# A change to a kernel

A Trainium2 kernel in Tile. Each change is traced through the code before it is run; then its result is given, and at the end why.

## The inputs

From the reference program:

~~~python
D_MODEL = 1024
BATCH = 1
SEQ = 256
DEPTH = 1
MIX_WIDTH = D_MODEL
MLA_WIDTH = MIX_WIDTH // 2
RET_WIDTH = MIX_WIDTH - MLA_WIDTH
MLA_HEADS = 4
MLA_NOPE_DIM = 128
MLA_ROPE_DIM = 64
MLA_QK_DIM = MLA_NOPE_DIM + MLA_ROPE_DIM
MLA_V_DIM = MLA_WIDTH // MLA_HEADS
MLA_Q_RANK = 256
MLA_KV_RANK = 128
Q_BLOCK = 128
RET_HEADS = 4
RET_HEAD_DIM = RET_WIDTH // RET_HEADS
RET_CHUNK = 128
MEM_TOKENS = 256
CROSS_HEADS = 4
CROSS_HEAD_DIM = D_MODEL // CROSS_HEADS
N_GROUPS = 4
EXPERTS_PER_GROUP = 8
N_EXPERTS = N_GROUPS * EXPERTS_PER_GROUP
TOP_K = 2
EXPERT_FF = 256
ROPE_BASE = 10000.0
EPS = 1e-6
NEG_INF = -1e30
IN_SPLITS = (MLA_Q_RANK, MLA_KV_RANK, MLA_ROPE_DIM, RET_WIDTH, RET_WIDTH, RET_WIDTH, RET_WIDTH)
IN_COLS = sum(IN_SPLITS)
DEPTH_2 = 2
HEAD_DIM = 64
FOX_HEADS = 8
FOX_WIDTH = FOX_HEADS * HEAD_DIM
POOL_GROUPS = 4
POOL_WINDOWS = (2, 4, 8, 16)
POOL_WIDTH = D_MODEL - FOX_WIDTH
POOL_GROUP_DIM = POOL_WIDTH // POOL_GROUPS
RWKV_HEADS = D_MODEL // HEAD_DIM
def setup_inputs(seed=0):
    out = dict(first_inputs(seed))
    for name, value in second_inputs(seed + 1).items():
        if name != "x":
            out[name + "_2"] = value
    return out
def setup_inputs(seed=0):
    import zlib
    import numpy as np
    out = dict(_drawn_inputs(seed))
    spreads = {}
    factors = {'mla_q_norm_g': 7.082,
     'mla_kv_norm_g': 8.0,
     'mla_q_qk_g': 8.0,
     'mla_k_qk_g': 8.0,
     'ret_gn_g': 13.815,
     'cross_norm_g': 8.0,
     'mem_norm_g': 4.01,
     'cross_q_qk_g': 4.271,
     'cross_k_qk_g': 4.673,
     'hy_f_bias_2': 21.808,
     'hy_q_gain_2': 118.944,
     'hy_k_gain_2': 123.4,
     'rw_k_k_2': 200.0,
     'rw_ln_b_2': 200.0,
     'moe_norm_g': 8.0,
     'router_b_group': 8.0,
     'router_b_expert': 8.0,
     'ffn_norm_2': 3.246,
     'hy_pool_scale_2': 33.063,
     'rw_w0_2': 3.654,
     'rw_w1_2': 8.0,
     'rw_w2_2': 8.0,
     'rw_a0_2': 2.776,
     'rw_a1_2': 3.354,
     'rw_a2_2': 3.321,
     'rw_k_a_2': 20.662,
     'rw_r_k_2': 2.979,
     'rw_ln_w_2': 44.842}
    for name, (base, spread) in spreads.items():
        noise = np.random.default_rng([zlib.crc32(name.encode()), seed]).standard_normal(out[name].shape)
        drawn = base * np.exp(spread * noise) if base else spread * noise
        out[name] = __import__('jax').numpy.asarray(drawn.astype(out[name].dtype))
    for name, factor in factors.items():
        out[name] = (out[name] * factor).astype(out[name].dtype)
    return out
~~~

## The kernel

This version passes the check below. Parts that the changes do not touch are left out, as marked.

~~~python
import math
from contextlib import ExitStack, contextmanager
from itertools import chain
import numpy as np
import concourse.bass as bass
import concourse.tile as tile
from concourse import mybir
F32 = mybir.dt.float32
F32R = mybir.dt.float32r
I32 = mybir.dt.int32
U32 = mybir.dt.uint32
AF = mybir.ActivationFunctionType
ALU = mybir.AluOpType
AX = mybir.AxisListType
PSUM = bass.MemoryType.PSUM
P = 128
D = 1024
T = 256
NEG = -1e30
EPS = 1e-6
NRAW = 5
# ... lines 22 to 31 stand in the diff
    f32 = np.float32
    i = np.arange(P)
    causal = np.where(i[None, :] <= i[:, None], 0.0, NEG)
    inv = [np.power(10000.0, -np.arange(n, dtype=np.float64) / n).astype(f32) for n in (32, 64)]
    c["base"] = np.concatenate([np.eye(P), causal, np.tile(np.concatenate(inv)[None, :], (P, 1))], axis=1).astype(f32)
    j, t = np.arange(P)[:, None], np.arange(T)[None, :]
    ret = []
    for h in range(4):
        lg = math.log1p(-(2.0 ** (-5 - h)))
        ret.append(np.where(t >= j, np.exp((t - j) * lg) * (128 ** -0.5), 0.0))
# ... lines 42 to 45 left out
    tt = np.arange(T)
# ... lines 47 to 87 left out
def pack(inp):
# ... lines 89 to 92 left out
    g, u, d = (np.asarray(inp[f"expert_w_{n}"])[0] for n in ("gate", "up", "down"))
# ... lines 94 to 102 left out
class Feat:
    def __init__(self, b, nk, tag, bufs, pool=None):
        self.h = []
        for k in range(0, nk, 4):
            n = min(4, nk - k)
            self.h.append(
                [
                    (pool or b.pp).tile([P, n * T], F32R, tag=tag if tag == "k4" else f"{tag}{s}", bufs=bufs or 2, name=b.nm(tag)).rearrange("p (k c) -> p k c", k=n)
                    for s in range(2)
                ]
            )
    def k(self, k, lo=0, hi=T):
        return [self.h[k // 4][s][:, k % 4, lo:hi] for s in range(2)]
    def blk(self, k, n, lo=0, hi=T):
        return [self.h[k // 4][s][:, k % 4 : k % 4 + n, lo:hi] for s in range(2)]
# ... lines 118 to 120 left out
    def k(self, k, lo=0, hi=T):
        return [self.h[k // 4][:, k % 4, s, lo:hi] for s in range(2)]
# ... lines 123 to 126 left out
        self.f, self.k0 = f, k0
    def k(self, k, lo=0, hi=T):
        return self.f.k(self.k0 + k, lo, hi)
class Norm:
# ... lines 131 to 134 left out
    def half(self, c):
        b = self.b
        for i in range(2 * c, 2 * c + 2):
# ... lines 138 to 141 left out
            for k in range(2):
                f1, f2 = self.f.k(2 * i + k)
                src = ps[:, k * T : (k + 1) * T]
# ... lines 145 to 147 left out
        self.last = i_.ins, j_.ins
# ... lines 149 to 164 left out
class Block:
    def __init__(self, ctx, tc, I, C, out, dbg=None, phases="ABCDEFG"):
        self.ctx, self.tc, self.nc, self.I, self.C, self.out = ctx, tc, tc.nc, I, C, out
# ... lines 168 to 170 left out
        self.wp = e(tc.tile_pool(name="wp", bufs=1))
# ... lines 172 to 176 left out
        self.n2, self.n4, self.nf, self.nw, self.sw = 8, 4, 4, 3, 1024
# ... lines 178 to 182 left out
        if "A" in phases or "B" in phases:
            with tc.tile_pool(name="pM", bufs=1, reuse_waits="tile") as self.pm:
                if "A" in phases:
                    self.n2, self.nw, self.sw = 6, 4, 512
                    with tc.tile_pool(name="pA", bufs=1, reuse_waits="tile") as self.pp:
                        x = self.phase_a(x, "B" in phases)
                    self.dump("xA", x)
                if "B" in phases:
# ... lines 191 to 195 left out
                    with tc.tile_pool(name="pB", bufs=1, reuse_waits="tile") as self.pp:
# ... lines 197 to 199 left out
        if "C" in phases:
# ... lines 201 to 203 left out
            with tc.tile_pool(name="pC", bufs=1, reuse_waits="tile") as self.pp:
# ... lines 205 to 211 left out
        self.n2, self.nf, self.nw, self.sw = 8, 4, 3, 1024
        for l, (a, b) in enumerate(("DE", "FG")):
            self.ffn_pool = None
            if a in phases:
                with tc.tile_pool(name="p" + a, bufs=1, reuse_waits="tile") as self.pp:
# ... lines 217 to 231 left out
    def right(self, name):
        return self.tc.tile_pool(name=name, bufs=1, side="right", reuse_waits="tile")
    def nm(self, s="t"):
        self.n += 1
        return f"{s}_{self.n}"
    def t(self, shape, tag, bufs=1, dt=F32):
        pool = self.small if shape[-1] * (shape[1] if len(shape) > 2 else 1) <= 32 else self.side or self.pp
        return pool.tile(list(shape), dt, tag=tag, bufs=bufs, name=self.nm(tag))
    def s2(self, n, p=P):
        return self.pp.tile([P, 512], F32, tag="s2", bufs=self.n2, name=self.nm("s2"))[:p, :n]
    def s4(self, n, p=P):
        return self.pp.tile([P, 1024], F32, tag="s4", bufs=self.n4, name=self.nm("s4"))[:p, :n]
    def psa(self, w=512):
        return self.pa.tile([P, 512], F32, tag="acc", name=self.nm("acc"))[:, :w]
    def psb(self, w=512, p=P):
        return self.pb.tile([P, 512], F32, tag="ps", name=self.nm("ps"))[:p, :w]
# ... lines 248 to 253 left out
    def mm(self, out, lhsT, rhs, start, stop):
        return self.nc.tensor.matmul(out, lhsT, rhs, start=start, stop=stop, skip_group_check=True)
    def mm3(self, out, a, b, start, stop):
        self.mm(out, a[0], b[0], start, False)
        self.mm(out, a[0], b[1], False, False)
        self.mm(out, a[1], b[0], False, stop)
    def tr(self, out, in_):
        k = in_.shape[0]
        self.nc.tensor.transpose(out, in_, self.ident[:k, :k])
    def act(self, out, in_, func=AF.Copy, **kw):
        self.nc.scalar.activation(out, in_, func, **kw)
    def tt(self, out, a, b, op):
        self.nc.vector.tensor_tensor(out, a, b, op)
    def stt(self, out, a, s, b, op0=ALU.mult, op1=ALU.mult):
        self.nc.vector.scalar_tensor_tensor(out, a, s, b, op0, op1)
    def ts(self, out, a, s1, s2=None, op0=ALU.mult, op1=None):
# ... lines 270 to 281 left out
    def split(self, src, tag="f", bufs=2):
        shape = list(src.shape)
# ... lines 284 to 291 left out
    def split_to(self, a, b, src, sub=None):
        i = self.nc.scalar.copy(a, src)
        j = (sub or self.nc.vector).tensor_tensor(b, src, a.bitcast(F32), ALU.subtract)
        self.last_split = i.ins, j.ins
    @contextmanager
    def behind(self, *ins):
        with ExitStack() as s:
            for i in ins:
                s.enter_context(self.tc.issue_after(i))
            yield
# ... lines 302 to 305 left out
    def wchunk(self, w, k0, nk, c0, ncol):
        if (k0, nk, c0, ncol) in self.early:
            return self.early.pop((k0, nk, c0, ncol))
        r = self.wp.tile([P, CW], F32, tag="w", bufs=NRAW, name=self.nm("w"))
        r = r[:, : nk * ncol].rearrange("p (k c) -> p k c", k=nk)
        ins = self.nc.sync.dma_start(r, w[k0 * P : (k0 + nk) * P, c0 : c0 + ncol].rearrange("(k p) c -> p k c", p=P))
        if self.ahead < 18:
            with self.behind(ins.ins):
                self.load_experts(1)
        return r
    def wsplit(self, r):
        nk, ncol = r.shape[1], r.shape[2]
        step = max(1, self.sw // ncol)
        out = []
        for k0 in range(0, nk, step):
            n = min(step, nk - k0)
            w = max(self.sw, ncol)
            ab = [
                (self.sp or self.pp).tile([P, w], F32R, tag=f"w{s}", bufs=self.nw, name=self.nm("ws"))[: r.shape[0], : n * ncol].rearrange("p (k c) -> p k c", k=n)
                for s in (1, 2)
            ]
            self.split_to(*ab, r[:, k0 : k0 + n, :], self.sub)
            out += [[ab[0][:, j, :], ab[1][:, j, :]] for j in range(n)]
        return out
    def lin_tm_g(self, f, w, c0, ncol, nk, evac, ts=(0, 1)):
        ps = {t: self.psa(ncol) for t in ts}
        step = min(nk, CW // ncol)
        for k0 in range(0, nk, step):
            kk = min(step, nk - k0)
            w12 = self.held.get((k0, c0)) or self.wsplit(self.wchunk(w, k0, kk, c0, ncol))
            for k in range(kk):
                for t in ts:
                    self.mm3(
                        ps[t],
                        f.k(k0 + k, t * P, (t + 1) * P),
                        w12[k],
                        k0 + k == 0,
                        k0 + k == nk - 1,
                    )
            if k0 + step >= nk:
                for late in [evac(t, ps[t]) for t in ts]:
                    if late:
                        late()
            yield
    def lin_tm(self, *a):
        for _ in self.lin_tm_g(*a):
# ... lines 352 to 355 left out
        for _ in range(n):
# ... lines 357 to 372 left out
        at = 0
# ... lines 374 to 385 left out
    def to_fm(self, src, nk, f, t, k0=0):
# ... lines 387 to 393 left out
    def new_f(self, nk=8, tag="f", bufs=None):
        return Feat(self, nk, tag, bufs or self.nf)
# ... lines 396 to 413 left out
        ps = self.psb(T)
# ... lines 415 to 427 left out
        sq = self.s2(512).rearrange("p (h w) -> p h w", h=H)
# ... lines 429 to 442 left out
        kk = self.s2(2 * n).rearrange("p (t n) -> p t n", t=2)
        self.ts(kk, ang, 1.0 / (2 * math.pi))
        magic = 12582912.0
        self.ts(kk, kk, magic, op0=ALU.add)
        self.ts(kk, kk, magic, op0=ALU.subtract)
# ... lines 448 to 476 left out
    def softmax(self, ps, n, H, scale, diag=None):
# ... lines 478 to 488 left out
        nm = self.t([P, 8], "nmx", 4)[:, :H]
# ... lines 490 to 494 left out
        rc = self.t([P, 8], "rc", 4)[:, :H]
# ... lines 496 to 499 left out
    def phase_a(self, x, with_memory):
        nc, I = self.nc, self.I
        rows = self.vec_b(I["rowA"], 1280, "rowA")
        gq, gkv, gqq, gkk, gg = (rows[:, a:b] for a, b in ((0, 256), (256, 384), (384, 576), (576, 768), (768, 1280)))
        f, rx, _ = self.norm_fm([x[:, 0, :], x[:, 1, :]], self.col["attn_norm_g"])
# ... lines 505 to 507 left out
        W = I["w_in"][0]
# ... lines 509 to 553 left out
        mix = self.mla(cb, fc, gqq, gkk)
# ... lines 555 to 560 left out
    def lin_res(self, f, w, x, after=None, parts=((0, (0, 1), 0), (1, (0, 1), 1))):
# ... lines 562 to 572 left out
        nc, I = self.nc, self.I
        mix = self.new_f()
# ... lines 575 to 645 left out
        fq, fk = FeatView(fc, 0), FeatView(fc, 2)
# ... lines 647 to 683 left out
    def units(self, scores, turn, us, n, after=None):
# ... lines 685 to 707 left out
        ps = self.psb(512)
# ... lines 709 to 746 left out
    def memory(self):
        nc, I = self.nc, self.I
        m = self.pm.tile([P, 2, D], F32, name="mem")
        nc.gpsimd.dma_start(m, I["mem"][0].rearrange("(t p) d -> p t d", p=P))
        rows = self.pm.tile([P, 512], F32, name="rowB")
# ... lines 752 to 755 left out
        W = I["cross_w_kv"][0]
# ... lines 757 to 759 left out
            def k(_, *a):
                return box["f"].k(*a)
# ... lines 762 to 768 left out
        nc, I = self.nc, self.I
        self.fillers(*self.rest)
        self.fill(2)
        f, _, he = self.norm_fm([x[:, 0, :], x[:, 1, :]], self.col["cross_norm_g"], self.po, "o")
# ... lines 773 to 807 left out
    def cross_out(self, o, x, after=None):
# ... lines 809 to 827 left out
    def phase_c(self, x, o, with_next):
        nc, I = self.nc, self.I
# ... lines 830 to 843 left out
        pl = self.psb(72).rearrange("p (t e) -> p t e", t=2)
# ... lines 845 to 873 left out
        s2 = self.t([P, 2], "ssD")
        self.tt(s2, ss[:, :, 0], ss[:, :, 1], ALU.add)
        r = self.rstd(s2, 1.0 / D, EPS, self.small.tile([P, 2], F32, name="rC"))
        lg = self.pp.tile([P, 2, 36], F32, name="lg")
        self.tt(lg, pl, r.unsqueeze(2).broadcast_to([P, 2, 36]), ALU.mult)
        route = self.route(lg, bb, iota)
        A = next(route)
        pp = self.psb(64).rearrange("p (t e) -> p t e", t=2)
# ... lines 882 to 893 left out
        Pm, ins = slots(0)
# ... lines 895 to 904 left out
        for g in range(8):
# ... lines 906 to 972 left out
            if g < 7:
                with self.tc.issue_after(got.ins):
                    Pm, _ = slots(g + 1)
        for n in range(2):
            for t in range(2):
                sl = slice(n * 512, (n + 1) * 512)
# ... lines 979 to 985 left out
    def overflow(self, x, r, gain, over, acc, ow):
        nc = self.nc
        W = self.I["experts"].rearrange("(g n h) p c -> g n h p c", n=12, h=2)
        raw = lambda n: ow[:, :n]
# ... lines 990 to 999 left out
        with self.tc.For_i(0, 8) as g, self.tc.For_i(0, 2) as i, self.tc.For_i(0, 2) as j:
# ... lines 1001 to 1005 left out
            for b in range(2):
                pg, pu = self.psb(T), self.psb(T)
# ... lines 1008 to 1025 left out
    def route(self, lg, bb, iota):
# ... lines 1027 to 1032 left out
        def best(v, nm_):
            top, at = tl(nm_ + "m", 8), self.pp.tile([P, 8], U32, name=nm_ + "i")
# ... lines 1035 to 1059 left out
        for t in both:
            last = nc.vector.scalar_tensor_tensor(A[:, t], iota[:, :32], ei[t][:, 1:2], A[:, t], ALU.is_equal, ALU.add)
# ... lines 1062 to 1076 left out
    def lin_fm_g(self, f, w, c0, ncol, nk, evac):
        for j in range(0, ncol, 256):
            ps = self.psa(512)
            for k0 in range(0, nk, 4):
                kk = min(4, nk - k0)
                w12 = self.wsplit(self.wchunk(w, k0, kk, c0 + j, 256))
                self.fm_acc(ps, w12, f, k0, kk, nk)
                if k0 + 4 >= nk:
                    evac(j // 256, ps)
                yield
    def lin_fm(self, *a):
        for _ in self.lin_fm_g(*a):
            pass
    def fm_acc(self, ps, w12, f, k0, kk, nk):
        for k in range(kk):
            for b in range(2):
                self.mm3(
                    ps[:, b * T : (b + 1) * T],
                    [w[:, b * P : (b + 1) * P] for w in w12[k]],
                    f.k(k0 + k),
                    k0 + k == 0 and b == 0,
                    k0 + k == nk - 1,
                )
    def phase_d(self, x, with_ffn):
        nc, I = self.nc, self.I
        I = {k[:-2]: v for k, v in I.items() if k.endswith("_2")}
        side = self.right("pDs")
        self.side = side.__enter__()
        rows = self.t([P, 128], "rowD", 1)
        gq, gk = rows[:, :64], rows[:, 64:]
        band = self.t([P, 4, 384], "band", 1)
        pw = self.t([P, 4, P], "pw", 1)
        psc = self.t([P, 4], "psc", 1)
        f, rx, he = self.norm_fm([x[:, 0, :], x[:, 1, :]], self.col["mix_norm_2"][:, :8])
        W = I["hy_w_in"][0]
# ... lines 1112 to 1148 left out
        def pools():
            for g in range(0, 4, 2):
                pp = self.psb(512)
                for j in range(2):
                    us = [u[:, k, (g + j) * P : (g + j + 1) * P] for k in range(2)]
                    self.mm(pp[:, j * T : (j + 1) * T], us[0], band[:, g + j, :T], True, False)
                    self.mm(pp[:, j * T + P : (j + 1) * T], us[1], band[:, g + j, T:], False, True)
                pl = self.s2(512)
# ... lines 1157 to 1160 left out
                for j in range(2):
                    src = pm[:, j * T : (j + 1) * T]
# ... lines 1163 to 1170 left out
        def forget():
            r = self.wchunk(W, 0, 8, 2048, 8)
            w12 = [self.pp.tile([P, 1024], F32R, tag=f"w{s}", bufs=self.nw, name=self.nm("ws")).rearrange("p (k r h) -> p k r h", k=8, r=16) for s in (1, 2)]
# ... lines 1174 to 1195 left out
        def turn(p, t, h0, par):
            H = 4 // (t + 1)
            hs = slice(h0 + par, h0 + 2 * H, 2)
            for kt in range(t + 1):
# ... lines 1200 to 1202 left out
                src = pq.rearrange("p (h c) -> p h c", h=H)
# ... lines 1204 to 1207 left out
        self.fillers(
            self.lin_tm_g(f, W, 1024, 512, 8, lambda t, ps: self.act(v[:, t, :], ps, scale=rx[t])),
            self.lin_fm_g(f, W, 1536, 512, 8, sg_evac),
            self.lin_tm_g(f, W, 2056, 512, 8, lambda t, ps: self.act(u[:, t, :], ps, scale=rx[t])),
# ... lines 1212 to 1218 left out
        nc.sync.dma_start(pw, I["hy_pool_w"][0].rearrange("g c d -> c g d"))
# ... lines 1220 to 1224 left out
        self.act(sg, sg, AF.Sigmoid)
        for h0 in range(0, 8, 4):
            po = self.psb(512)
            for h in range(h0, h0 + 4):
                r = slice(h % 2 * 64, h % 2 * 64 + 64)
                c = (h - h0) // 2 * T
                self.mm(po[r, c : c + T], v[:, 0, h * 64 : (h + 1) * 64], pT[0][:, h, :], True, False)
                self.mm(po[r, c + P : c + T], v[:, 1, h * 64 : (h + 1) * 64], pT[1][:, h, :], False, True)
            b = h0 // 2
            z = self.s2(512).rearrange("p (b c) -> p b c", b=2)
            self.tt(z, po.rearrange("p (b c) -> p b c", b=2), sg[:, b : b + 2, :], ALU.mult)
            self.split_to(*o.blk(b, 2), z)
        side.__exit__(None, None, None)
        self.side = None
        return self.lin_res(o, I["hy_w_out"][0], x, self.open_ffn(x, 0) if with_ffn else None)
    def phase_f(self, x, with_ffn):
        nc = self.nc
        I = {k[3:-2]: v[0] for k, v in self.I.items() if k.startswith("rw_")}
        self.n2, self.nf, self.nw, self.sw = 7, 3, 3, 512
        side_ = self.right("pFs")
        side = side_.__enter__()
        c_ = {}
        for n in ("cum", "gmask", "sel"):
            c_[n] = side.tile(list(self.C[n].shape), F32, name="c_" + n)
        k8 = lambda slot, w=2048: (self.pp if slot in (0, 6) else side).tile([P, 2080], F32, tag=f"k8{slot}", bufs=1, name=self.nm("k8"))[:, :w]
        k4 = lambda n, tag="k4", bufs=8: side.tile([P, D], F32, tag=tag, bufs=bufs, name=self.nm(n))
        k32 = lambda n: k4(n).rearrange("p (a b) -> p a b", a=32)
        fmt = lambda slot: k8(slot).rearrange("p (i c t) -> p i c t", i=8, c=4)
        kb = lambda n, dt=F32: self.pp.tile([P, 4160], dt, tag="kb", bufs=1, name=self.nm(n))
        sg = kb("sg")[:, :2048].rearrange("p (t d) -> p t d", t=2)
        mu = self.col["rw_mu_2"]
        a0c, kkc, kac, rkc = (self.col[f"rw_{n}_2"] for n in ("a0", "k_k", "k_a", "r_k"))
        hF = k8(0).rearrange("p (k c) -> p k c", k=8)
        dF = k8(6).rearrange("p (k c) -> p k c", k=8)
        dg = self.norm_diag([x[:, 0, :], x[:, 1, :]])
        with self.behind(self.rooted):
            for n, ap in c_.items():
                nc.gpsimd.dma_start(ap, self.C[n])
        for b in range(4):
            ps = self.psb(512)
            for k in range(2):
                for t in range(2):
                    self.mm(ps[:, k * T + t * P : k * T + (t + 1) * P], x[:, t, (2 * b + k) * P : (2 * b + k + 1) * P], dg[t], True, True)
            for k in range(2):
                self.act(hF[:, 2 * b + k, :], ps[:, k * T : (k + 1) * T], AF.Copy, scale=self.col["mix_norm_2"][:, 8 + 2 * b + k : 9 + 2 * b + k])
# ... lines 1270 to 1284 stand in the diff
                xm = self.s2(512).rearrange("p (k c) -> p k c", k=2)
                for k in range(2):
                    c = i * 8 + b + k
# ... lines 1288 to 1361 stand in the diff
        em = k8(4, 2080).rearrange("p (i c j) -> p i c j", i=8, c=4)
        for t in range(2):
            for i in range(0, 8, 2):
                pc = self.psb(260)
                for b in range(2):
                    self.mm(pc[:, b * 130 : b * 130 + 130], sg[:, t, (i + b) * P : (i + b + 1) * P], c_["cum"], True, True)
                pv = pc.rearrange("p (b c j) -> p b c j", b=2, c=2)
                for d, sc in ((ep, 1.0), (em, -1.0)):
                    self.act(d[:, i : i + 2, 2 * t : 2 * t + 2, :], pv, AF.Exp, scale=sc)
        Dc = side.tile([P, 8, 3], F32, name="Dc")
        self.tt(Dc, ep[:, :, 0:3, 64], em[:, :, 1:4, 0], ALU.mult)
        def fl(ap):
            return ap.rearrange("p i c t -> p (i c) t")
        def f4(ap):
            return ap.rearrange("p i (c q) t -> p (i c) q t", q=2)
        def p4(ps):
            return ps.rearrange("p (n q t) -> p n q t", q=2, t=64)
# ... lines 1379 to 1387 stand in the diff
        Us = lambda q: slice(64 - 64 * q, 128 - 64 * q)
        def v_evac(c):
            cs = slice(c * 512, c * 512 + 512)
            def go(t, ps):
                for q in range(2):
                    self.act(UV[2 * t + q][Ks(q), cs], ps[Ks(q)])
            return go
        kan = side.tile([P, 8], F32, name="kan")
        self.ts(kan, kac, -1.0, 1.0, ALU.mult, ALU.add)
        KB = kb("kb")[:, :4096].rearrange("p (i c x) -> p i c x", i=8, c=4)
        pairs = KB.rearrange("p i (c q) (h t) -> p (i c) (q h) t", q=2, h=2)
        keys = lambda sl: pairs[:, 2 * sl.start : 2 * sl.stop, 0:4:3, :]
        taken = lambda sl: pairs[:, 2 * sl.start : 2 * sl.stop, 1:3, :]
        kT = lambda rh, i, c: KB[rh, i, c, Ks(c % 2)]
        bT = lambda rh, i, c: KB[rh, i, c, Us(c % 2)]
        sel = c_["sel"]
        bon = side.tile([P, 2, 16], F32, name="bon")
# ... lines 1405 to 1419 stand in the diff
                self.act(sq[:, bs], ps[:, bs], AF.Square, scale=kkc[:, i : i + 1])
            nr = self.t([P, 2, 4], "nr", 2)
            self.ts(nr, head_sums(sq, sel.unsqueeze(1).broadcast_to([P, 2, 2])), 1e-24, op0=ALU.max)
            nc.vector.reciprocal(nr, nr)
            nx = self.s2(512).rearrange("p (t h w) -> p t h w", t=2, h=4)
            self.scaled = nc.scalar.activation(nx, nr.unsqueeze(3).broadcast_to([P, 2, 4, 64]), AF.Sqrt).ins
            for b in range(2):
                i = 2 * j + b
                self.act(taken(slice(i, i + 1)), p4(ps[:, b * T : (b + 1) * T]), AF.Copy, scale=kkc[:, i : i + 1])
            for b in range(2):
                i = 2 * j + b
                self.act(am[:, b * T : (b + 1) * T], av[:, i].rearrange("p c t -> p (c t)"), AF.Identity, scale=kac[:, i : i + 1], bias=kan[:, i : i + 1])
            pn = self.psb(512)
            for b in range(2):
                for t in range(2):
                    self.tr(pn[:, b * T + t * P : b * T + (t + 1) * P], nx[:, t, 2 * b : 2 * b + 2, :].rearrange("p h w -> p (h w)"))
            kk = taken(sl)
            self.tt(kk, kk, p4(pn), ALU.mult)
            self.stt(f4(ar[:, sl, :, 0, :]), kk, -1.0, f4(ep[:, sl, :, 0:64]), ALU.mult, ALU.mult)
# ... lines 1439 to 1470 stand in the diff
        nc.gpsimd.memset(Xl.rearrange("p a b -> p (a b)")[:, 0 : 1024 : 33], 1.0)
        gm = c_["gmask"]
        halves = [slice(64 * hh, 64 * hh + 64) for hh in range(2)]
        for p in range(2):
            pl = [self.psb(512).rearrange("p (n x) -> p n x", n=8) for _ in range(2)]
            for i in range(8):
                for q in range(2):
                    for ps, rh in zip(pl, halves):
                        last = self.mm(ps[Us(q), i, :], bT(rh, i, 2 * p + q), ar[rh, i, 2 * p + q, 0, :], True, True)
            for hh in range(2):
                for q in range(2):
                    for b in range(2):
                        r = slice(Us(q).start + 32 * b, Us(q).start + 32 * b + 32)
# ... lines 1484 to 1494 stand in the diff
            G.append(k8((2, 3, 4, 0)[c]).rearrange("p (h x) -> p h x", h=16))
            nc.gpsimd.memset(G[c][Us(q), :, 0:64], 0.0)
            parts = (Ks(q), slice(0, 64)), (slice(0, P), slice(64, P))
            for i0 in (0, 4):
                pp = [self.psa(512).rearrange("p (n x) -> p n x", n=4) for _ in range(2)]
                for i in range(i0, i0 + 4):
                    for ps, rh in zip(pp, halves):
                        self.mm(ps[:, i - i0, :], KB[rh, i, c, :], ar[rh, i, c, :, :].rearrange("p x t -> p (x t)"), True, True)
                for hh, ps in enumerate(pp):
                    for r, cs_ in parts:
                        if c == 3:
                            m = gm[r, P * q + cs_.start : P * q + cs_.stop].unsqueeze(1).broadcast_to([r.stop - r.start, 4, 64])
# ... lines 1507 to 1509 left out
                yield
            for r, cs_ in parts if c != 3 else ():
                m = gm[r, P * q + cs_.start : P * q + cs_.stop].unsqueeze(1)
                nc.gpsimd.tensor_tensor(G[c][r, :, cs_], G[c][r, :, cs_], m.broadcast_to([m.shape[0], 16, 64]), ALU.mult)
        BK = [k4("BK") for c in range(3)]
        def turned(c):
            for i0 in (0, 4):
                ps = self.psa(512)
                for i in range(i0, i0 + 4):
                    self.tr(ps[:, (i - i0) * P : (i - i0 + 1) * P], KB[:, i, c, :])
                self.act(BK[c][:, i0 * P : (i0 + 4) * P], ps)
                yield
        for c in range(4):
# ... lines 1523 to 1543 stand in the diff
                    for q in range(2):
                        for ps, rh in zip(pl, halves):
                            self.mm(ps[r[q], 8 * p + i, :], ar[rh, i, 2 * p + q, 0, 32:64], bT(rh, i, 2 * p + q)[:, 0:32], True, True)
            for hh in range(2):
                for q in range(2):
                    self.act(Lo[r[q], hh::2, :], pl[hh][r[q]])
            yield
# ... lines 1551 to 1559 stand in the diff
        X = [self.pp.tile([P, D], F32R, tag="f1", bufs=self.nf, name=self.nm("X")).bitcast(F32).rearrange("p (n t) -> p n t", n=16) for _ in range(2)]
        P1 = Ll
        places = [(p, q, slice(16 * p, 16 * p + 16), *(slice(Us(q).start + s, Us(q).start + s + 32) for s in (0, 32))) for p in range(2) for q in range(2)]
        for p, q, ns, b0, b1 in places:
            nc.gpsimd.memset(X[p][b1, :, 0:32], 0.0)
        def merge(lhs, rk, rhs, copies):
            for p in range(2):
                ps = self.psb(512).rearrange("p (n s) -> p n s", n=16)
# ... lines 1568 to 1572 left out
        def to_p1(ps, p, q, ns, b0, b1):
            self.moved = nc.vector.tensor_copy(P1[b0, ns], ps[b0]).ins
        def to_x(ps, p, q, ns, b0, b1):
            self.merged = nc.vector.tensor_copy(X[p][b0, :, 32:64], ps[b0]).ins
        merge(Lo, 1, XC, to_p1)
        merge(YC, 0, P1, to_x)
        with self.behind(self.moved):
            for p, q, ns, b0, b1 in places:
                self.act(X[p][b0, :, 0:32], XC[b0, ns])
                filled = nc.scalar.copy(X[p][b1, :, 32:64], XC[b1, ns])
        held = {}
        both = kb("held", F32R)[:, :4096].rearrange("p (n s k c) -> p n s k c", n=2, s=2, k=2)
        for k0 in (0, 2):
            r = self.wchunk(I["w_o"], k0, 2, 512, 512)
            ab = both[:, k0 // 2]
            with self.behind(self.merged, filled.ins):
                self.split_to(ab[:, 0], ab[:, 1], r)
            held[k0, 512] = [[ab[:, 0, k], ab[:, 1, k]] for k in range(2)]
        gb = [[self.s2(512) for _ in range(2)] for _ in range(2)]
        pool = nc.gpsimd.tensor_tensor
        h8 = lambda ap: ap.rearrange("p (h c) -> p h c", h=8)
        for p in range(2):
            for hb in range(2):
                for q in range(2):
                    bq = bon[Ks(q), p, hb::2].unsqueeze(2).broadcast_to([64, 8, 64])
                    pool(h8(gb[p][hb][Ks(q)]), h8(UV[2 * p + q][Ks(q), hb * 512 : hb * 512 + 512]), bq, ALU.mult)
        Rp = [k4("R") for q in range(2)]
        for q in range(2):
            ins = nc.gpsimd.memset(Rp[q][Ks(q)], 0.0)
        for hb in range(2):
            sl = slice(hb * 512, (hb + 1) * 512)
            ln = [self.s2(512) for _ in range(2)]
            for n in range(2):
                nc.gpsimd.dma_start(ln[n], self.I["rowF"][n * D + hb * 512 : n * D + hb * 512 + 512].partition_broadcast(P))
            with self.tc.issue_after(ins.ins):
                for p in range(2):
                    pool(gb[p][hb], gb[p][hb], ln[1], ALU.add)
                    pool(gb[p][hb], gb[p][hb], gt[p][:, sl], ALU.mult)
                    pool(gt[p][:, sl], ln[0], gt[p][:, sl], ALU.mult)
        S = [None]
        states = k4("S").rearrange("p (n i v) -> p n i v", n=2, i=8)
        o = self.new_f()
        yss, todo = [], []
        hs_ = lambda h: slice((h % 2 * 8 + h // 2) * 64, (h % 2 * 8 + h // 2 + 1) * 64)
        cs = lambda h: slice(h // 2 * 64, h // 2 * 64 + 64)
        heads = [range(hb, 16, 2) for hb in range(2)]
        half = [slice(hb * 512, hb * 512 + 512) for hb in range(2)]
        pr, pu = [self.psb(512) for _ in range(2)], [self.psb(512) for _ in range(2)]
# ... lines 1621 to 1640 left out
        for c in range(4):
# ... lines 1642 to 1660 left out
            if c < 3:
                S.append(states[:, c % 2])
                for hb in range(2):
# ... lines 1664 to 1671 left out
                    ins = nc.vector.tensor_tensor(new, pv, Dc[r, :, c].unsqueeze(2).broadcast_to([64, 8, 64]), ALU.mult)
# ... lines 1673 to 1702 left out
        self.n2, self.n4, self.nf, self.nw, self.sw = 8, 4, 4, 3, 1024
# ... lines 1704 to 1706 left out
        pp = self.ffn_pool.__enter__()
# ... lines 1708 to 1723 left out
    def ffn(self, x, l):
        nc, I = self.nc, self.I
        self.pp, self.side, self.n2, self.nf, self.nw, self.sw = self.ffn_set
# ... lines 1727 to 1732 left out
        def down(c, h12):
            ws = []
# ... lines 1735 to 1738 left out
            steps = [(b, *a) for a in places for b in range(2)] if c == n - 1 else [(b, *a) for b in range(2) for a in places]
# ... lines 1740 to 1747 left out
        def paired(ps, w12, k0):
            for k in range(4):
                for b in range(2):
                    a1, a2 = [w[:, b * P : (b + 1) * P] for w in w12[k]]
# ... lines 1752 to 1759 left out
        for c in range(n):
            prods = []
            for w in (wg, wu):
                ps = self.psb(512) if c == 0 else [self.psb(512) for _ in range(2)]
                for k0 in (0, 4):
                    if first:
                        w12 = first.pop(0)
                    else:
                        with self.behind(*self.ffn_norm.last if c == 0 else ()):
                            w12 = self.wsplit(self.wchunk(w, k0, 4, c * 256, 256))
# ... lines 1770 to 1774 left out
            pg, pu = prods
# ... lines 1776 to 1787 left out
        for t in range(2):
            for m in range(2):
                sl = slice(m * 512, (m + 1) * 512)
                self.stt(x[:, t, sl], acc[2 * t + m], rx[t], x[:, t, sl], ALU.mult, ALU.add)
        return x
    def group_norm(self, ps, H, W, eps, engines=2, root=False):
# ... lines 1794 to 1815 left out
        for h in range(H):
            sl = slice(h * W, (h + 1) * W)
# ... lines 1818 to 1826 left out
def kernel(**inputs):
# ... lines 1828 to 1830 left out
    arrays, I, C = {}, {}, {}
    inputs = {k: np.asarray(v) for k, v in inputs.items()}
    inputs.update(pack(inputs))
    for name in _INS:
        a = np.ascontiguousarray(inputs[name])
        arrays[f"in_{name}_dram"] = a
        I[name] = nc.dram_tensor(f"in_{name}_dram", a.shape, mybir.dt.from_np(a.dtype), kind="ExternalInput").ap()
# ... lines 1838 to 1846 left out
~~~

## The check

Each version is built for the chip and then run in the instruction-level simulator with its race detector on. The run must end, and the outputs must be finite and agree with the reference within bounds. A version can fail by a data race, a semaphore race, a deadlock, NaN or inf, wrong values, a read of memory that it has not written, or a refusal by the build. The simulator fills memory that was never written with NaN and refuses most reads of bytes that still belong to an earlier tile. Tile gives a tile its slot at its first write; tiles of one tag take their slots in the order in which the code first writes them, while other ready work may be reordered; a deadlock over slots is found when the kernel is built.

## Change 1, to the kernel above

~~~diff
--- before.py
+++ after.py
@@ -22,10 +22,10 @@
 NPC = 10
 CW = 1024
 BETWEEN = dict(
-    keys=("v", "", "", "v", "", "", "", "v"),
-    removals=("v", "v", "", ""),
-    substitution="vcvvpgpggtgtppgttppt",
-    chunks=(("", "", "tt"), ("p", "p", ""), ("", "", ""), ("", "", "")),
+    keys=("", "", "", "", "", "", "", ""),
+    removals=("r", "", "", ""),
+    substitution={0: "r", 4: "r", 8: "rc", 12: "r", 16: "r", 20: "r", 24: "r", 28: "pvpvpvtptvpvvvpvtptgggggtt"},
+    chunks=(("", "", ""), ("p", "p", ""), ("", "", ""), ("", "", "")),
 )
 def make_consts():
     c = {}
@@ -1270,15 +1270,6 @@
             s = slice(2 * b, 2 * b + 2)
             self.tt(dF[:, s, 1:], hF[:, s, : T - 1], hF[:, s, 1:], ALU.subtract)
             self.ts(dF[:, s, 0:1], hF[:, s, 0:1], -1.0)
-        def mix_apart(i):
-            f = Feat(self, 8, "k4", 8, side)
-            for b in range(0, 8, 2):
-                xm = k4("xm", "uv", 2)[:, :512].rearrange("p (k c) -> p k c", k=2)
-                m = mu[:, i * 8 + b : i * 8 + b + 2].unsqueeze(2).broadcast_to([P, 2, T])
-                nc.gpsimd.tensor_tensor(xm, dF[:, b : b + 2, :], m, ALU.mult)
-                nc.gpsimd.tensor_tensor(xm, xm, hF[:, b : b + 2, :], ALU.add)
-                self.split_to(*f.blk(b, 2), xm, nc.gpsimd)
-            return f
         def mix(i, f=None, blocks=range(0, 8, 2)):
             f = f or self.new_f()
             for b in blocks:
@@ -1288,74 +1279,50 @@
                     self.stt(xm[:, k, :], dF[:, b + k, :], mu[:, c : c + 1], hF[:, b + k, :], ALU.mult, ALU.add)
                 self.split_to(*f.blk(b, 2), xm)
             return f
-        def rows(ap, n, extra=None):
+        def rows(ap, n, extra=None, at=0):
             r = self.wp.tile([P, CW], F32, tag="w", bufs=NRAW, name=self.nm("w"))
-            nc.sync.dma_start(r[:n], ap)
-            m = n
+            nc.sync.dma_start(r[at : at + n], ap)
             if extra is not None:
-                nc.sync.dma_start(r[n : n + 1], extra.unsqueeze(0))
-                m = n + 1
-            return self.wsplit(r[:m].rearrange("p (k c) -> p k c", k=2))
-        def small_split(n):
-            return [self.pp.tile([P, T], F32R, tag=f"lo{s}", bufs=2, name=self.nm("lo"))[:n] for s in range(2)]
-        def low_rank(f, w1):
-            ps = self.psb(T, 64)
-            w12 = self.wsplit(self.wchunk(w1, 0, 8, 0, 64))
-            for k in range(8):
-                self.mm3(ps, w12[k], f.k(k), k == 0, k == 7)
-            return ps
-        def low_split(ps, func, n):
-            u = self.s2(T, n)
-            if n > 64:
-                nc.vector.memset(u[64:n], 1.0)
-            self.act(u[:64], ps, func)
-            us = small_split(n)
-            self.split_to(us[0], us[1], u)
-            return us
-        fa = mix_apart(4)
-        fg = mix_apart(5)
+                nc.sync.dma_start(r[at + n : at + n + 1], extra.unsqueeze(0))
+            return r
+        def scaled(r, parts):
+            nk = r.shape[1]
+            m = self.s2(nk * r.shape[2]).rearrange("p (k c) -> p k c", k=nk)
+            return m, [
+                nc.vector.tensor_tensor(
+                    m[:, :, c0 : c0 + n], r[:, :, c0 : c0 + n], mu[:, i * 8 + k0 : i * 8 + k0 + nk].unsqueeze(2).broadcast_to([P, nk, n]), ALU.mult
+                )
+                for i, k0, c0, n in parts
+            ]
+        wl = self.wp.tile([P, CW], F32, tag="w", bufs=NRAW, name=self.nm("w")).rearrange("p (k c) -> p k c", k=8)
+        for n, c0 in (("w1", 0), ("a1", 64)):
+            nc.sync.dma_start(wl[:, :, c0 : c0 + 64], I[n].rearrange("(k p) c -> p k c", p=P))
+        w2 = rows(I["w2"], 64, I["w0"])
+        a2 = rows(I["a2"], 64, at=64)
+        ws = [scaled(wl[:, k0 : k0 + 4], ((1, k0, 0, 64), (4, k0, 64, 64)))[0] for k0 in (0, 4)]
+        pw = self.psb(T)
+        for k in range(8):
+            self.mm(pw, wl[:, k, :], hF[:, k, :], k == 0, False)
+        for k in range(8):
+            self.mm(pw, ws[k // 4][:, k % 4, :], dF[:, k, :], False, k == 7)
+        lo = self.pp.tile([P, T], F32, tag="lo", bufs=2, name=self.nm("lo"))
+        ua = self.pp.tile([P, T], F32, tag="lo", bufs=2, name=self.nm("lo"))
+        uw = lo[:65]
+        nc.vector.memset(lo[64:65], 1.0)
+        self.act(uw[:64], pw[:64], AF.Tanh)
+        nc.vector.tensor_copy(ua[64:], pw[64:])
+        fk = mix(2)
         ar = side.tile([P, 4096], F32, name="ar").rearrange("p (i c x t) -> p i c x t", i=8, c=4, x=2)
-        fr = mix(0)
-        fw = self.new_f()
-        pr = [self.psa(512) for _ in range(4)]
-        for k in range(8):
-            raw = self.wchunk(I["w_r"], k, 1, 0, D)
-            for j in range(4):
-                if j % 2 == 0:
-                    w = self.wsplit(raw[:, :, j * 256 : j * 256 + 512])[0]
-                self.fm_acc(pr[j], [[a[:, j % 2 * 256 : j % 2 * 256 + 256] for a in w]], fr, k, 1, 8)
-            if k in range(1, 5, 1):
-                with self.behind(*self.last_split):
-                    mix(1, fw, (2 * (k - 1) // 1,))
-        for j in range(4):
-            self.act(ar[:, 2 * j : 2 * j + 2, :, 1, :].rearrange("p i c t -> p (i c) t"), pr[j].rearrange("p (n t) -> p n t", t=64))
-        uw = low_split(low_rank(fw, I["w1"]), AF.Tanh, 65)
-        ua = low_split(low_rank(fa, I["a1"]), AF.Copy, 64)
-        pg = self.psb(512)
-        for k0 in (0, 4):
-            w12 = self.wsplit(self.wchunk(I["g1"], k0, 4, 0, 160))
-            for k in range(4):
-                for b, n in ((0, P), (1, 32)):
-                    self.mm3(pg[:n, b * T : (b + 1) * T], [w[:, b * P : b * P + n] for w in w12[k]], fg.k(k0 + k), k0 + k == 0 and b == 0, k0 + k == 7)
-        gu = []
-        for b, n in ((0, P), (1, 32)):
-            u = self.pp.tile([P, T], F32, tag="lg", bufs=2, name=self.nm("lg"))[:n]
-            self.act(u, pg[:n, b * T : (b + 1) * T], AF.Sigmoid)
-            gu.append(u)
-        ws = rows(I["w2"], 64, I["w0"])
         for t in range(2):
             for c in range(2):
                 po = self.psb(512)
-                self.mm3(po, [q[:, t * P : (t + 1) * P] for q in uw], ws[c], True, True)
+                self.mm(po, uw[:, t * P : (t + 1) * P], w2[:65, c * 512 : c * 512 + 512], True, True)
                 self.act(sg[:, t, c * 512 : c * 512 + 512], po, AF.Sigmoid)
-        fv = mix_apart(3)
-        ws = rows(I["a2"], 64)
         av = fmt(2)
         for i in range(0, 8, 2):
             po = self.psb(512)
             for b in range(2):
-                j = i + b
-                self.mm3(po[:, b * T : (b + 1) * T], [q[:, j % 4 * P : (j % 4 + 1) * P] for q in ws[j // 4]], ua, True, True)
+                self.mm(po[:, b * T : (b + 1) * T], a2[64:, (i + b) * P : (i + b + 1) * P], ua[64:], True, True)
             for b in range(2):
                 self.act(av[:, i + b].rearrange("p c t -> p (c t)"), po[:, b * T : (b + 1) * T], AF.Sigmoid, bias=a0c[:, i + b : i + b + 1])
         ep = k8(3, 2080).rearrange("p (i c j) -> p i c j", i=8, c=4)
@@ -1379,9 +1346,6 @@
         def p3(ps):
             return ps.rearrange("p (n t) -> p n t", t=64)
         arx = lambda x_, sl: ar[:, sl, :, x_, :].rearrange("p i c t -> p (i c) t")
-        for j in range(4):
-            sl = slice(2 * j, 2 * j + 2)
-            self.tt(arx(1, sl), arx(1, sl), fl(ep[:, sl, :, 1:65]), ALU.mult)
         uv = k8(6)
         UV = [uv[:, :D], uv[:, D:], k4("UV", "uv", 2), k4("UV", "uv", 2)]
         Ks = lambda q: slice(64 * q, 64 * q + 64)
@@ -1405,15 +1369,15 @@
         rks = side.tile([P, 8, 2], F32, name="rks")
         self.tt(rks, sel.unsqueeze(1).broadcast_to([P, 8, 2]), rkc.unsqueeze(2).broadcast_to([P, 8, 2]), ALU.mult)
         sums = []
-        def head_sums(src, by):
-            ps = self.psb(8).rearrange("p (t h) -> p t h", t=2)
+        def head_sums(src, by, psum=None):
+            ps = (psum or self.psb)(8).rearrange("p (t h) -> p t h", t=2)
             for t in range(2):
                 for b in range(2):
                     self.mm(ps[:, t, 2 * b : 2 * b + 2], src[:, b * T + t * P : b * T + (t + 1) * P], by[:, b], True, True)
             return ps
         def k_evac(j, ps):
             sl = slice(2 * j, 2 * j + 2)
-            sq, am, bo = self.s2(512), self.s2(512), self.s2(512)
+            sq, am = self.s2(512), self.s2(512)
             for b in range(2):
                 i = 2 * j + b
                 bs = slice(b * T, (b + 1) * T)
@@ -1439,32 +1403,63 @@
             self.tt(kk, kk, f4(be[:, sl]), ALU.mult)
             self.tt(am, am, ps, ALU.mult)
             self.tt(keys(sl), p4(am), f4(em[:, sl, :, 1:65]), ALU.mult)
+        def r_evac(j, ps):
+            sl = slice(2 * j, 2 * j + 2)
+            bo = self.s2(512)
+            self.tt(arx(1, sl), p3(ps), fl(ep[:, sl, :, 1:65]), ALU.mult)
             nc.gpsimd.tensor_tensor(p4(bo), f4(ar[:, sl, :, 1, :]), keys(sl), ALU.mult)
             sums.append((j, bo))
             if j:
                 bonus()
         def bonus():
             j, bo = sums.pop(0)
-            nc.vector.tensor_copy(bon[:, :, 4 * j : 4 * j + 4], head_sums(bo, rks[:, 2 * j : 2 * j + 2, :]))
-        fk = mix(2)
-        be = fmt(0)
+            nc.vector.tensor_copy(bon[:, :, 4 * j : 4 * j + 4], head_sums(bo, rks[:, 2 * j : 2 * j + 2, :], self.psa))
+        be = ar[:, :, :, 1, :]
         for j in range(4):
             sl = slice(2 * j, 2 * j + 2)
-            nc.gpsimd.tensor_tensor(fl(be[:, sl]), fl(av[:, sl]), fl(em[:, sl, :, 1:65]), ALU.mult)
-        def aside(steps):
-            self.sub = nc.gpsimd
-            for _ in steps:
-                self.sub = None
+            self.tt(fl(be[:, sl]), fl(av[:, sl]), fl(em[:, sl, :, 1:65]), ALU.mult)
+        fr = mix(0, Feat(self, 8, "k4", 8, side))
+        fv = [self.pp.tile([P, D], F32R, tag=f"f{s}", bufs=self.nf, name=self.nm("fv")).bitcast(F32).rearrange("p (k c) -> p k c", k=4) for s in (1, 2)]
+        for k in range(8):
+            self.stt(fv[k // 4][:, k % 4, :], dF[:, k, :], mu[:, 24 + k : 25 + k], hF[:, k, :], ALU.mult, ALU.add)
+        pg = self.psb(320).rearrange("p (t c) -> p t c", t=2)
+        for k0, nk in ((0, 6), (6, 2)):
+            r = self.wchunk(I["g1"], k0, nk, 0, 160)
+            for k1 in range(0, nk, 3):
+                n = min(3, nk - k1)
+                m, _ = scaled(r[:, k1 : k1 + n], ((5, k0 + k1, 0, 160),))
+                for k in range(n):
+                    kk = k0 + k1 + k
+                    for t in range(2):
+                        for f_, w_ in ((hF, r[:, k1 + k]), (dF, m[:, k])):
+                            self.mm(pg[:, t], f_[:, kk, t * P : (t + 1) * P], w_, kk == 0 and t == 0 and f_ is hF, kk == 7 and f_ is dF)
+        gs = self.s2(320).rearrange("p (t c) -> p t c", t=2)
+        self.act(gs, pg, AF.Sigmoid)
+        gu = [self.pp.tile([P, T], F32, tag="lg", bufs=2, name=self.nm("lg"))[:n] for n in (P, 32)]
+        for (b, n), u in zip(((0, P), (1, 32)), gu):
+            ps = self.psb(T, n)
+            for t in range(2):
+                self.tr(ps[:, t * P : (t + 1) * P], gs[:, t, b * P : b * P + n])
+            nc.vector.tensor_copy(u, ps)
+        def values():
+            for c in range(2):
+                ps = [self.psa(512) for _ in range(2)]
+                for k0 in range(0, 8, 2):
+                    w = self.wchunk(I["w_v"], k0, 2, c * 512, 512)
+                    for k in (k0, k0 + 1):
+                        for t in range(2):
+                            self.mm(ps[t], fv[k // 4][:, k % 4, t * P : (t + 1) * P], w[:, k - k0], k == 0, k == 7)
+                    if k0 < 6:
+                        yield
+                for t in range(2):
+                    v_evac(c)(t, ps[t])
                 yield
-                self.sub = nc.gpsimd
-            self.sub = None
-        steps = {"v": chain.from_iterable(aside(self.lin_tm_g(fv, I["w_v"], c * 512, 512, 8, v_evac(c))) for c in range(2))}
+        steps = {"v": values(), "r": self.lin_fm_g(fr, I["w_r"], 0, D, 8, r_evac)}
         def run(spec):
             for k in spec:
                 next(steps[k], None)
         for s, _ in zip(BETWEEN["keys"], self.lin_fm_g(fk, I["w_k"], 0, D, 8, k_evac)):
             run(s)
-        bonus()
         Lc, Lo, Ll, Xl = (k32(n) for n in ("Lc", "Lo", "Ll", "Xl"))
         XC = Lc
         nc.gpsimd.memset(Xl, 0.0)
@@ -1484,11 +1479,9 @@
                         self.act(Lc[r, 16 * p + hh : 16 * p + 16 : 2, :], pl[hh][r, :, 32 * b : 32 * b + 32])
                 run(BETWEEN["removals"][2 * p + hh])
         nc.vector.transpose(Ll, Lc.rearrange("p n t -> p t n"))
-        for s in range(31):
-            n, m = 31 - s, s + 1
-            pr = self.s2(n * m).rearrange("p (a b) -> p a b", a=n)
-            self.tt(pr, Ll[:, m:, s : s + 1].broadcast_to([P, n, m]), Xl[:, s : s + 1, 0:m].broadcast_to([P, n, m]), ALU.mult)
-            self.tt(Xl[:, m:, 0:m], Xl[:, m:, 0:m], pr, ALU.add)
+        Lp = [self.psb(512).rearrange("p (t s) -> p t s", t=32) for _ in range(2)]
+        for h in range(2):
+            nc.scalar.copy(Lp[h], Ll[:, :, 16 * h : 16 * h + 16])
         G = []
         def products(c):
             q = c % 2
@@ -1523,21 +1516,17 @@
             nc.gpsimd.memset(UV[c][Us(c % 2)], 0.0)
         gt = []
         def gate():
-            gs_ = []
-            for b, n in ((0, P), (1, 32)):
-                gs_.append(small_split(n))
-                self.split_to(*gs_[b], gu[b])
-            gss = [rows(I["g2"][b * P : b * P + n, :], n) for b, n in ((0, P), (1, 32))]
+            g2 = [rows(I["g2"][b * P : b * P + n, :], n) for b, n in ((0, P), (1, 32))]
             gt.extend(self.wp.tile([P, CW], F32, tag="w", bufs=NRAW, name=self.nm("gt")) for _ in range(2))
             for c in range(2):
                 for t in range(2):
                     po = self.psa(512)
-                    for b in range(2):
-                        self.mm3(po, [q[:, t * P : (t + 1) * P] for q in gs_[b]], gss[b][c], b == 0, b == 1)
+                    for b, n in ((0, P), (1, 32)):
+                        self.mm(po, gu[b][:, t * P : (t + 1) * P], g2[b][:n, c * 512 : c * 512 + 512], b == 0, b == 1)
                     self.act(gt[t][:, c * 512 : c * 512 + 512], po)
                     yield
         def corners():
-            pl = [self.psb(512).rearrange("p (n s) -> p n s", n=16) for _ in range(2)]
+            pl = [self.psa(512).rearrange("p (n s) -> p n s", n=16) for _ in range(2)]
             r = [slice(Us(q).start + 32, Us(q).start + 64) for q in range(2)]
             for p in range(2):
                 for i in range(8):
@@ -1551,9 +1540,16 @@
         steps["c"] = corners()
         steps["p"] = chain.from_iterable(products(c) for c in range(4))
         steps["t"] = chain.from_iterable(turned(c) for c in range(3))
-        steps["g"] = aside(gate())
-        with self.behind(last.ins, self.scaled):
-            run(BETWEEN["substitution"])
+        steps["g"] = gate()
+        pr2 = self.psb(512)
+        for s in range(31):
+            n, m = 31 - s, s + 1
+            at = s % 2 * 256
+            pr = pr2[:, at : at + n * m].rearrange("p (a b) -> p a b", a=n)
+            self.tt(pr, Lp[s // 16][:, m:, s % 16 : s % 16 + 1].broadcast_to([P, n, m]), Xl[:, s : s + 1, 0:m].broadcast_to([P, n, m]), ALU.mult)
+            self.tt(Xl[:, m:, 0:m], Xl[:, m:, 0:m], pr, ALU.add)
+            with self.behind(last.ins, self.scaled):
+                run(BETWEEN["substitution"].get(s, ""))
         YC = k8(0)[:, :D].rearrange("p (a b) -> p a b", a=32)
         nc.vector.transpose(XC.rearrange("p n t -> p t n"), Xl)
         inverse = nc.vector.transpose(YC.rearrange("p n s -> p s n"), Xl.rearrange("p t s -> p s t"))
~~~

### Trace

1. The hunks, in order.
- `BETWEEN`: no steps between keys, one `r` in `removals`, `substitution` keyed by `s`, `tt` dropped from `chunks`.
- Low-rank part: `mix_apart`, `small_split` (tags `lo0`, `lo1`) and the early `w_r` loop go. New are `wl`, `w2`, `a2` (tag `w`), `scaled` (tag `s2`), `pw`, `lo`/`ua` (tag `lo`, 2 slots), fp32 matmuls and an earlier `fk`.
- The scaling of `arx(1, sl)` moves into `r_evac`.
- `head_sums` takes a PSUM source; `bo` leaves `k_evac`.
- `r_evac`; `be` aliases `ar[:, :, :, 1, :]`; `fr` on tag `k4`; `fv` on tags `f1`, `f2`; `pg`, `gs`, `gu`; `values()`; the trailing `bonus()` is removed.
- `Lp`: two `psb` tiles copied from `Ll`.
- `gate` in fp32; `corners` on `psa`.
- The substitution loop moves down, with products in `pr2` (PSUM) and steps interleaved.

2. Low-rank operands. `wl` columns 0:64 and 64:128 are both filled by DMA, and each `ws` is 4·128 = 512 wide with both parts written. `pw` has `start` only on its first matmul. `w2[:65]` is 64 rows plus `w0`; `lo[64:65]` is memset to 1.0. `a2[64:]` and `ua[64:]` both start at partition 64 and both are written there. These reads are covered.

3. Gate input. The chunks are 6·160 = 960 ≤ 1024 and `scaled` takes 3·160 = 480 ≤ 512; `kk` runs 0..7. Two groups share the bank of `pg`, and `start` is set only at `kk == 0 and t == 0 and f_ is hF`. The Trainium skill, "PSUM — Partial Sum Buffer", allows this for disjoint columns: group `t = 1` finds its bits clear and overwrites. Columns 0:160 and 160:320 are disjoint.

4. Does `r_evac` overwrite `be` too early? The last read, `self.tt(kk, kk, f4(be[:, sl]), ALU.mult)`, is in `k_evac`, and all `keys` entries are empty. The first `r` comes in `removals`, after the key loop, so the write is traced after the reads of the same tile.

5. PSUM in the substitution. `n*m` is 31 at s = 0, 256 at s = 15 (`at` = 256, end 512) and 31 at s = 30, so `pr` stays inside `pr2`. Each `self.tt` has one PSUM input (`Lp`, then `pr`), the limit for VectorE. `Lp` and `pr2` hold three `psb` slots; the printed `pr, pu = ...` line holds four. The interleaved steps use only `psa`, at most two for `values` plus two for `products`, and `ffn` indexes four `acc` tiles. The `k4` slots are four for `fr` plus `Lc, Lo, Ll, Xl`, eight of eight; `BK` is first written at s = 28, after the last read of `fr` at s = 24.

6. Who writes `bon`? `lin_fm_g(fr, ...)` yields 4·2 = 8 times; the `r` letters are one in `removals` and seven at s = 0, 4, ..., 24. `r_evac(0)` runs at s = 0 without `bonus`; s = 8, 16 and 24 pop j = 0, 1 and 2. Entry j = 3 stays in `sums`, and the removed `bonus()` is not added back in any hunk. `bq = bon[Ks(q), p, hb::2]` reads all 16 columns, so columns 12:16 are read unwritten. This is a run-time fault.

7. Counting `"pvpvpvtptvpvvvpvtptgggggtt"`: v = 8, t = 6, g = 5, p = 7 (positions 1, 3, 5, 8, 11, 15, 18). The counts for `values` (8 yields), `turned` (6) and `gate` (4) are met. `products` yields twice per `c`; the passing string had six `p`, leaving c = 3 to `chunks`. The seventh `p` now enters c = 3: `G.append(k8((2, 3, 4, 0)[c])...)` takes tag `k80`, `bufs=1`, and `nc.gpsimd.memset(G[c][Us(q), :, 0:64], 0.0)` writes it. After the loop, `YC = k8(0)` needs that one slot and is written second. `G[3]` is released only after its second half, traced by a `p` of `chunks[1]`, and after its readers. `YC` feeds `merge(YC, 0, P1, to_x)`, which fills `X`. The chunk lines that read `X` and `G[3]` are left out. If those readers of `G[3]` follow from `X`, as the order of the passing code suggests, this is a slot cycle that the build reports as a deadlock.

8. Tags of `fv`. `Feat` names its tags `f"{tag}{s}"` for `s in range(2)`, that is `f0` and `f1`. `fv` uses `for s in (1, 2)`: `fv[0]` takes the third `f1` slot beside `fk`'s two, and `fv[1]` opens tag `f2`, which no other printed line names, with `bufs=self.nf` = 3 slots of 4096 bytes. Growth in `self.pp` is 12288 + 2048 (`lo`) − 4096 (`lo0`, `lo1`) = 10240 bytes per partition. No tag of `side` is dropped.

9. The sum in bytes per partition while phase F runs.
- `pp`, by the printed lines alone: `s2` 7·2048 = 14336; `f0`, `f1`, `f2` 36864; `w1`, `w2` 6·2048 = 12288; `k80`, `k86` 16640; `kb` 16640; `lg` 2048; `lo` 2048. Total 100864.
- `side`: `k82`..`k84` 24960; `k4` 32768; `uv` 8192; `ar` 16384; `cum` 520 (130 columns); `gmask` 1024 (256 columns); `sel`, `Dc`, `kan`, `bon`, `rks` 328. Total 84176.
- `wp` 5·4096 = 20480; `x` 8192; `ident` at least 512.
The total is 214224. The Trainium skill, "SBUF — State Buffer", gives 224 KiB less 16 KiB of descriptor scratch, about 208 KiB. The same sum for the passing version is 203984, which fits. The new one is over by about 1,200 bytes, before the `small` pool, `self.col` and the other constants, whose allocations are left out and can only add. The sum counts every listed tag at its full `bufs`; the line that creates `nc` is left out.

10. Weighing. Three faults follow from the steps. The unwritten `bon[:, :, 12:16]` is met only in a run, and both others stop the build before one. Of the slot cycle on `k80` and the lack of space for `pp` and `side`, the shortage should be met first. Its margin is thin and depends on all three `f2` slots being reserved; were they not, the deadlock of step 7 would be the first failure. The forecast is a refusal for lack of SBUF space, with the deadlock second and the unwritten read third.

Verdict before the run: the build refuses it (chance of passing: 2 in 100).

### Result

The version was refused by the build.

~~~text
ValueError: Not enough space for pool "pFs" with 82.25 kb per partition, max_allocated=0 in MemoryType.SB. There was 74.75 kb per partition left
  Pool allocated at kernel.py:1245
  line 1839, in kernel: with ExitStack() as ctx:
~~~

## Trying a fix

Steps 8 and 9: the message's pool `pFs` wants 82.25 kb against 74.75 left, short by 7.5, while needless tag `f2` reserves 12. `fk` leaves a slot of `f0` free. The patch also mends step 6 (`bonus()` missing) and step 7 (seventh `p`), which this refusal hid.

~~~diff
--- before.py
+++ after.py
@@ -25,5 +25,5 @@
     keys=("", "", "", "", "", "", "", ""),
     removals=("r", "", "", ""),
-    substitution={0: "r", 4: "r", 8: "rc", 12: "r", 16: "r", 20: "r", 24: "r", 28: "pvpvpvtptvpvvvpvtptgggggtt"},
+    substitution={0: "r", 4: "r", 8: "rc", 12: "r", 16: "r", 20: "r", 24: "r", 28: "pvpvpvtptvpvvvpvttgggggtt"},
     chunks=(("", "", ""), ("p", "p", ""), ("", "", ""), ("", "", "")),
 )
@@ -1420,5 +1420,5 @@
             self.tt(fl(be[:, sl]), fl(av[:, sl]), fl(em[:, sl, :, 1:65]), ALU.mult)
         fr = mix(0, Feat(self, 8, "k4", 8, side))
-        fv = [self.pp.tile([P, D], F32R, tag=f"f{s}", bufs=self.nf, name=self.nm("fv")).bitcast(F32).rearrange("p (k c) -> p k c", k=4) for s in (1, 2)]
+        fv = [self.pp.tile([P, D], F32R, tag=f"f{s}", bufs=self.nf, name=self.nm("fv")).bitcast(F32).rearrange("p (k c) -> p k c", k=4) for s in (0, 1)]
         for k in range(8):
             self.stt(fv[k // 4][:, k % 4, :], dF[:, k, :], mu[:, 24 + k : 25 + k], hF[:, k, :], ALU.mult, ALU.add)
@@ -1551,4 +1551,5 @@
             with self.behind(last.ins, self.scaled):
                 run(BETWEEN["substitution"].get(s, ""))
+        bonus()
         YC = k8(0)[:, :D].rearrange("p (a b) -> p a b", a=32)
         nc.vector.transpose(XC.rearrange("p n t -> p t n"), Xl)
~~~

Without `f2` the space left becomes 86.75 kb, above 82.25. `fk` and `fv` fill three slots each of `f0` and `f1`; `o` and `X` follow once these are read. Six `p` leave `G[3]` to `chunks`, after `YC`, as in the passing version. `bonus()` writes columns 12:16 of `bon` from the last `bo`, with `acc` tiles free by then. The remaining risk is an order or slot fault in left-out lines, or accuracy; a pass is more likely. Chance of passing: 77 in 100.

The patched version passed the check.

The run confirms that the three edits together pass; the patched version was not run on a chip. `(0, 1)` cures the shortage. The `bonus()` and `p` hunks were not tested alone, so no run shows that either fault was there; step 6 follows from printed lines, but the slot cycle of step 7 rests on left-out `chunks` lines. Dropping one `p` gives up interleaving the first half of `G[3]` with the substitution.

## Why change 1 failed

The rule comes from the message and the code: a pool must fit in what the pools already open leave, and a tag is charged for its `bufs`, not for the one tile that uses it. Before the change no tag `f2` existed. `pFs` did not grow; by the sum of step 8, `self.pp` was 10240 bytes smaller, so about 84.75 kb were left for it.

On a chip. The build refuses this version, so no program exists and nothing reaches a chip.

The trace in hindsight. Steps 8 and 9 decided it and hold: step 9's 84176 bytes for `side` is within 48 of what `pFs` asks for. Its excess of about 1,200 was a lower bound resting on left-out allocations; the true shortage is 7680. One slot of 4096 cannot cover that, so step 10's doubt closes: `f2` is charged all three slots. The earlier kernel fit with the same `pFs`, so the growth of `self.pp`, which is the charge of `f2` less 2048, is at least 7680; two slots would give only 6144, three give 10240. Step 10 was wrong that the margin was thin and needed all three slots: with two charged, the pool would still have been short by 3584 bytes.

The patched version also takes away both secondary faults of the forecast. `bonus()` after the loop pops j = 3 (step 6), and the string has six `p`, not seven (step 7).

To carry over. When a new tile is meant to borrow slots of an existing tag through a formatted name, expand the name and compare it with the tags already in that pool; a new tag costs `bufs` times the tile size, which must be added to the per-partition sum of all pools open at once.
